# Transformer layer with latent and forget-gate attention and 64-expert routing

A Trainium2 kernel in Tile, and a series of changes to it. Each change is traced through the code, then its result is given.

The kernel runs one layer over 512 tokens: projections, two attention branches, an output projection into `acc`, a router and 64 experts. TensorE does the matrix products, many with operands split into `F32R` high and low parts, while VectorE, ScalarE and GpSimd share the elementwise work. The router scatters token numbers and gate weights into the DRAM `table`, and `load_slots` copies them into `tb`, one column for each tile of 128 expert slots. For each tile `fetch` gathers token rows, `turn` transposes them, `first` and `hide` form the hidden rows, `expert_out` writes the scaled result to `yH` and `yL`, and `combine` adds it to `acc` through a one-hot matmul. Semaphores and slot reuse are derived from the accesses of each tile, and `follow` adds scheduling edges.

## The inputs

The reference program's inputs, by name, type and shape:

~~~text
x: float32 [1, 512, 1024]
c: float32 [1, 1024]
positions: int32 [1, 512]
w_mod: float32 [1, 1024, 6144]
b_mod: float32 [1, 6144]
g_mix_norm: float32 [1, 1024]
w_in: float32 [1, 1024, 4008]
b_forget: float32 [1, 8]
g_q_lat: float32 [1, 256]
w_q_up: float32 [1, 256, 768]
g_kv_lat: float32 [1, 128]
w_kv_up: float32 [1, 128, 1024]
w_o_mla: float32 [1, 512, 1024]
w_o_fox: float32 [1, 512, 1024]
w_out: float32 [1, 1024, 1024]
g_ffn_norm: float32 [1, 1024]
w_router: float32 [1, 1024, 64]
b_router: float32 [1, 64]
w_exp_gate: float32 [1, 64, 1024, 256]
w_exp_up: float32 [1, 64, 1024, 256]
w_exp_down: float32 [1, 64, 256, 1024]
w_sh_gate: float32 [1, 1024, 256]
w_sh_up: float32 [1, 1024, 256]
w_sh_down: float32 [1, 256, 1024]
g_final: float32 [1024]
~~~

## The kernel

This version passes the check below. Parts that the changes do not touch are left out, as marked.

~~~python
import math
from contextlib import ExitStack
import numpy as np
import concourse.bass as bass
import concourse.tile as tile
from concourse import mybir
from concourse.bass import ds
F32 = mybir.dt.float32
F32R = mybir.dt.float32r
BF = mybir.dt.bfloat16
I32 = mybir.dt.int32
I16 = mybir.dt.int16
U32 = mybir.dt.uint32
AF = mybir.ActivationFunctionType
ALU = mybir.AluOpType
AX = mybir.AxisListType
PSUM = bass.MemoryType.PSUM
DRAM = bass.MemoryType.DRAM
D = 1024
S = 512
NT = S // 128
KD = D // 128
EPS = 1e-6
NEG = -1e30
MAGIC = 12582912.0
MAN, WB, LASTM = ["DVE", "Pool", "Activation"], 1, 1
WARM = 11, 26, 10
FILL = (3, 3, 4, 2, 2, 1)
SEEDED, LAG = 2, 2
GUB, KS, DLAG = 2, 6, 2
TG, NB, WIDE, NORD = 2, 2, 256, (0, 1)
SE = 1, 0, 3
PUSH, PUSH2 = (0, 1, 4), (0, 0, 2, 1)
EARLY = 1
SPL = (4, 7)
HOLD = 0
HREST = (1, 2, 3)
FOL = 1
SEQ = (((2, 3), ()), ((3, 3), ["n0"]), ((2, 2), ()), ((3, 2), ["s0", "n1", "r0"]), ((2, 1), ()), ((3, 1), ["s1", "p0", "r1"]),
       ((2, 0), ()), ((3, 0), ["n2", "n3", "c0", "p1", "s2", "s3", "c1", "r2", "p2", "c2", "r3", "h0", "p3", "c3"]))
SEQ = [(p, [(t[0], int(t[1])) for t in todo]) for p, todo in SEQ]
PW = {0: 3, 1: 3}
CHM, SOB, SOC = 0, 2, 2
ENTRY = "e1 g1 s0 s1 f0 u1 s2 s3 f1 s4 s5 s6 s7 s8 d1 e3 g3 u3"
BYACT, HALVES = 1, 2
MODS, GST, MODE = 2, 8, ["vvvvvvvv"] * 4
E0 = 4
UNITS = [3] * E0 + [4] + [3] * 10 + [2] * 41 + [1] * 8
def make_layout():
    small = [r for r in range(E0, 64) if UNITS[r] == 1]
    big = [r for r in range(E0, 64) if UNITS[r] > 2]
    mid = [r for r in range(E0, 64) if UNITS[r] == 2]
    head = [r for e in range(E0) for r in (e, small.pop(0))]
    spread = []
    for group in (big, mid):
# ... lines 56 to 58 left out
    for r in ranks:
        pieces, left = [], UNITS[r]
        while left:
            n = min(left, 4 - at % 4)
            pieces.append((at // 4, at % 4, n, UNITS[r] - left))
            at, left = at + n, left - n
        layout.append((r, pieces))
    assert at % 4 == 0
    return layout, at // 4
LAYOUT, TILES = make_layout()
def two_pi_parts():
    rest, parts = 2.0 * math.pi, []
    for _ in range(3):
        e = math.floor(math.log2(rest)) - 7
        q = math.floor(rest / 2.0 ** e) * 2.0 ** e
        parts.append(q)
        rest -= q
    return parts + [rest]
def build(ctx, tc, a, out, dbg=None):
    nc = tc.nc
    V, A, G, PE, SP = nc.vector, nc.scalar, nc.gpsimd, nc.tensor, nc.sync
    f = lambda ap: ap.bitcast(F32)
    def dump(name, ap):
        if dbg is not None and name in dbg:
            SP.dma_start(dbg[name], ap)
    def pool(name, bufs=1, stack=ctx, **kw):
        if kw.get("space") is not DRAM:
            kw["reuse_waits"] = "tile"
        return stack.enter_context(tc.tile_pool(name=name, bufs=bufs, **kw))
    const = pool("const")
    dram = pool("dram", space=DRAM)
    ident = const.tile([128, 128], F32, name="ident")
    G.memset(ident, 1.0)
    G.affine_select(ident, ident, [[1, 128]], ALU.is_equal, 0.0, base=0, channel_multiplier=-1)
    ones = const.tile([128, 128], F32, name="ones")
    G.memset(ones, 1.0)
    mh = const.tile([128, 4], F32, name="mh")
    G.memset(mh, -0.5)
    modd = dram.tile([6 * D], F32, name="modd")
# ... lines 98 to 100 left out
    identb = gp.tile([128, 128], BF, name="identb")
    V.tensor_copy(identb, ident)
    tri = gp.tile([128, 128], BF, name="tri")
    G.memset(tri, 0.0)
    G.affine_select(tri, tri, [[-1, 128]], ALU.is_ge, NEG, base=0, channel_multiplier=1)
    gates = [[gp.tile([128, S], F32, name=f"gate{j}{b}") for b in range(KD)] for j in range(2)]
    p1 = ExitStack()
    hpool = pool("hpool", stack=p1, side="right")
    hH = hpool.tile([128, KD, S], F32R, name="hH")
    hL = hpool.tile([128, KD, S], F32R, name="hL")
    cs = hpool.tile([128, 8, 32], F32, name="cs")
# ... lines 112 to 117 left out
    idle = o_p.tile([128, S], F32, name="idle", tag="oc")
    def warm(n):
        for _ in range(n):
            PE.matmul(idle[:, 0:128], ident, ident, start=True, stop=True)
    warm(WARM[0])
    def mm3(o, l, r, start, stop):
        PE.matmul(o, l[0], r[0], start=start, stop=False)
        PE.matmul(o, l[1], r[0], start=False, stop=False)
        return PE.matmul(o, l[0], r[1], start=False, stop=stop)
    def split(H, L, src, he, le):
        if he is A:
            A.copy(H, src)
        else:
            he.tensor_copy(H, src)
        return le.tensor_tensor(L, src, f(H), ALU.subtract)
# ... lines 133 to 137 left out
    def up_weights():
        wq = wup.tile([128, 2, 8, 96], F32, name="wq")
        SP.dma_start(wq, a["w_q_up"][0].rearrange("(k p) (h c) -> p k h c", p=128, c=96))
        wqH = wup.tile([128, 2, 8, 128], F32R, name="wqH")
        wqL = wup.tile([128, 2, 8, 128], F32R, name="wqL")
# ... lines 143 to 150 left out
        wk = wup.tile([128, 8, 128], F32, name="wk")
        SP.dma_start(wk, a["w_kv_up"][0].rearrange("p (h c) -> p h c", c=128))
        wkH = wup.tile([128, 2, 8, 64], F32R, name="wkH")
        wkL = wup.tile([128, 2, 8, 64], F32R, name="wkL")
# ... lines 155 to 158 left out
    def rope_tables():
        ropec = const.tile([128, 2], F32, name="ropec")
# ... lines 161 to 179 left out
    with ExitStack() as st:
        px = pool("px", 1, stack=st)
        crow = px.tile([128, 8], F32, name="crow")
        SP.dma_start(crow, a["c"].rearrange("o (p k) -> (o p) k", p=128))
        vec = px.tile([24, 128], F32, name="vec", tag="mk", bufs=2)
        SP.dma_start(vec[0:16], a["b_mod"][:, 0:2 * D].rearrange("o (r c) -> (o r) c", c=128))
        SP.dma_start(vec[16:24], a["g_mix_norm"].rearrange("o (r c) -> (o r) c", c=128))
        x = px.tile([128, NT, D], F32, name="x")
        wA = px.tile([128, KD, S], F32, name="wA")
        G.memset(wA[:, :, 456:512], 0.0)
        wG = wpool.tile([128, KD, 256], F32, name="wG", tag="raw")
        def load_k(k):
            w = px.tile([128, 8, 256], F32, name="wm", bufs=3)
# ... lines 193 to 204 left out
        ce = px.tile([128, 8], F32, name="ce")
# ... lines 206 to 210 left out
        sel4 = px.tile([128, 1], F32, name="sel4")
        V.tensor_reduce(sel4, ident[:, 0:128:32], AX.X, ALU.add)
        vps = tr_p.tile([128, S], F32, name="vps", tag="tr")
        PE.transpose(vps[:, 0:24], vec, ident[0:24, 0:24])
        vcol = px.tile([128, 24], F32, name="vcol")
# ... lines 216 to 218 left out
        heads = [mm_p.tile([128, S], F32, name=f"hd{j}", tag="mm") for j in range(3)]
        heads += [s_p.tile([128, S], F32, name=f"hd{j}", tag="s") for j in range(3, 5)]
        heads += [idle]
        ab = px.tile([128, 8, 2], F32, name="ab")
        mks, wks = {}, {}
        def mod_k(k):
            mp = tr_p.tile([128, S], F32, name="mp", tag="tr")
            for r in range(8):
                g = r % 4
                PE.matmul(mp[g * 32:(g + 1) * 32, 0:256], cs[:, r], wm[k][:, r], start=(r < 4), stop=(r >= 4))
            mks[k] = px.tile([128, 256], F32, name="mk", tag="mk", bufs=2)
            (A.copy if k else V.tensor_copy)(mks[k], mp[:, 0:256])
        def shift_k(k):
            mk = mks.pop(k)
            cp = tr_p.tile([128, S], F32, name="cp", tag="tr")
            for j in range(2):
                PE.matmul(cp[:, j:j + 1], mk[:, j * 128:(j + 1) * 128], sel4, start=True, stop=True)
            V.tensor_tensor(ab[:, k, 0:1], cp[:, 0:1], vcol[:, k:k + 1], ALU.add)
            V.tensor_scalar(ab[:, k, 1:2], cp[:, 1:2], vcol[:, 8 + k:9 + k], vcol[:, 16 + k:17 + k],
                            op0=ALU.add, op1=ALU.mult)
        def hidden_k(k):
            if k:
                shift_k(k)
            tp = tr_p.tile([128, S], F32, name="tp", tag="tr")
            for i in range(NT):
                PE.transpose(tp[:, i * 128:(i + 1) * 128], x[:, i, k * 128:(k + 1) * 128], ident)
            if k == 0:
                warm(WARM[2])
            h = wpool.tile([128, S], F32, name="h", tag="t2")
            V.tensor_scalar(h, tp, ab[:, k, 1:2], ab[:, k, 0:1], op0=ALU.mult, op1=ALU.add)
            split(hH[:, k], hL[:, k], h, A, V)
        def weights_k(k):
            H = px.tile([128, 768], F32R, name="wkH", bufs=2)
            L = px.tile([128, 768], F32R, name="wkL", tag="wkL", bufs=2)
            split(H[:, 0:512], L[:, 0:512], wA[:, k], A, V)
            split(H[:, 512:768], L[:, 512:768], wG[:, k], A, G)
            wks[k] = H, L
        def heads_k(k, js):
            H, L = wks[k]
            for j in js:
                c = slice(j * 128, (j + 1) * 128)
                mm3(heads[j], (H[:, c], L[:, c]), (hH[:, k], hL[:, k]), k == 0, k == KD - 1)
# ... lines 261 to 266 left out
        ssq = px.tile([128, NT], F32, name="ssq")
        rstd = px.tile([128, NT], F32, name="rstd")
        for i in range(NT):
            sq = px.tile([128, D], BF, name="sq", tag="wkL", bufs=2)
# ... lines 271 to 299 left out
    def w_chunk(c0, n=256):
        w = wpool.tile([128, KD, n], F32, name="w", tag="raw")
        SP.dma_start(w, wiv[:, :, c0:c0 + n])
        return w
    def w_split(src):
        H = wpool.tile([128, KD, 128], F32R, name="wH", tag="wH")
        L = wpool.tile([128, KD, 128], F32R, name="wL", tag="wL")
        split(H, L, src, A, V)
        return H, L
    def proj(W):
        o = mm_p.tile([128, S], F32, name="o", tag="mm")
        for k in range(KD):
            mm3(o, (W[0][:, k], W[1][:, k]), (hH[:, k], hL[:, k]), k == 0, k == KD - 1)
        return o
    def mod_steps():
        def close(q, ms):
            bm = wpool.tile([64, S], F32, name="bm", tag="t2")
# ... lines 317 to 319 left out
            if q == 4:
                gf = wpool.tile([64, S], F32, name="gf", tag="t2")
# ... lines 322 to 325 left out
            mp = mm_p.tile([128, S], F32, name="mp", tag="mm")
# ... lines 327 to 334 left out
        for q in range(2, 6):
            ms = modp.tile([128, D], F32, name="ms")
            for k in range(8):
                w = modp.tile([128, D], F32, name="w", bufs=3)
# ... lines 339 to 357 left out
    qT = mla.tile([96, 8, S], F32, name="qT")
    kT = mla.tile([96, 8, S], F32, name="kT")
    vm = mla.tile([128, NT, S], F32, name="vm")
    lat = pool("lat", 1, stack=lst)
    def gate_steps(tag):
        for j in range(2):
            for b in range(2 - 2 * j, KD):
                if b % 2 == 0:
                    wg = w_chunk(1960 + j * D + b * 128)
                W = w_split(wg[:, :, b % 2 * 128:b % 2 * 128 + 128])
                o = tag[0].tile([128, S], F32, name="o", tag=tag[1])
# ... lines 369 to 376 left out
    def fill(n):
        for _ in range(n):
            next(gate_iter, None)
    gq = const.tile([128, 2], F32, name="gq")
    SP.dma_start(gq, a["g_q_lat"].rearrange("o (k p) -> p (o k)", p=128))
    V.tensor_scalar(gq, gq, 1.0 / math.sqrt(96.0), None, op0=ALU.mult)
    gkv = const.tile([128, 1], F32, name="gkv")
    SP.dma_start(gkv, a["g_kv_lat"].rearrange("o p -> p o"))
    rf = lat.tile([128, S], F32, name="rf")
    sq = [lat.tile([128, S], F32, name=f"sq{j}") for j in range(3)]
# ... lines 387 to 394 left out
    ssum = tr_p.tile([128, S], F32, name="ssum", tag="tr")
    var = lat.tile([128, 2, 2 * NT], F32, name="var")
# ... lines 397 to 405 left out
    for m, (srcs, gain) in enumerate((([q0, q1], gq), ([kv0], gkv))):
        rs = tr_p.tile([128, S], F32, name="rs", tag="tr")
# ... lines 408 to 410 left out
        rsb = lat.tile([128, S], F32, name=f"rs{m}")
        A.copy(rsb, rs)
        for j, src in enumerate(srcs):
            y = sq[2 * m + j]
            H = lat.tile([128, S], F32R, name=f"nH{m}{j}")
            L = lat.tile([128, S], F32R, name=f"nL{m}{j}")
# ... lines 417 to 421 left out
    kp1 = wpool.tile([32, S], F32, name="kp1", tag="t2")
    kp2 = wpool.tile([32, S], F32, name="kp2", tag="t2")
# ... lines 424 to 428 left out
    def up_q(b):
        o = mm_p.tile([128, S], F32, name="o", tag="mm")
        for k in range(2):
            mm3(o, (wqH[:, k, b], wqL[:, k, b]), normed[k], k == 0, k == 1)
        return o
    for g in range(2):
        oa = up_q(4 + g)
        ob = up_q(6 + g)
        t1 = wpool.tile([128, S], F32, name="t1", tag="t2")
        t2 = wpool.tile([128, S], F32, name="t2", tag="t2")
# ... lines 439 to 444 left out
        for b in range(2 * g, 2 * g + 2):
# ... lines 446 to 448 left out
            o = mm_p.tile([128, S], F32, name="o", tag="mm")
# ... lines 450 to 453 left out
    for i in range(NT):
        o = mm_p.tile([128, S], F32, name="o", tag="mm")
# ... lines 456 to 462 left out
    bf = const.tile([128, 1], F32, name="bf")
    SP.dma_start(bf[64:72], a["b_forget"].rearrange("o h -> h o"))
    fg = lat.tile([128, S], F32, name="fg")
    fe = lat.tile([128, S], F32, name="fe")
# ... lines 467 to 474 left out
    cumF = lat.tile([128, S], F32, name="cumF")
    V.tensor_tensor_scan(cumF[fr], fe[fr], fg[fr], 0.0, ALU.mult, ALU.add)
    cumd = dram.tile([8, 6, S], F32R, name="cumd")
    cums = [lat.tile([128, S], F32R, name=f"cum{j}", tag=f"n{'HL'[j % 2]}0{j // 2}") for j in range(4)]
# ... lines 479 to 490 left out
    omH = omp.tile([128, 4, S], F32R, name="omH")
    omL = omp.tile([128, 4, S], F32R, name="omL")
    def attention(logits, v, oH, oL, att):
        for b in range(4):
            PT = {}
            for h in (2 * b, 2 * b + 1):
                P = []
                for i in range(NT):
                    n = (i + 1) * 128
                    sp = s_p.tile([128, S], F32, name="sp", tag="s")
# ... lines 501 to 503 left out
                    nm = att.tile([128, 3], F32, name="nm", tag="nm", bufs=6)
                    V.tensor_reduce(nm[:, 0:1], sp[:, :n], AX.X, ALU.max, negate=True)
                    p = att.tile([128, n], F32, name="p", tag=f"p{i}", bufs=1 if i == NT - 1 else 2)
# ... lines 507 to 510 left out
                for j in range(NT):
                    tp = tr_p.tile([128, S], F32, name="tp", tag="tr")
# ... lines 513 to 515 left out
                    pt = att.tile([128, m], F32, name="pt", tag=f"pt{j}", bufs=2)
# ... lines 517 to 521 left out
            oc = o_p.tile([128, S], F32, name="oc", tag="oc")
# ... lines 523 to 537 left out
    def mod_fill():
        for _ in range(MODS):
            next(steps, None)
    fst = ExitStack()
    fox = pool("fox", 1, stack=fst)
    qHL, kHH, qHd, kLd = (fox.tile([128, 8, S], F32R, name=n) for n in ("qHL", "kHH", "qHd", "kLd"))
    vf = fox.tile([128, NT, S], F32, name="vf")
# ... lines 545 to 566 left out
    for b in range(4):
# ... lines 568 to 571 left out
        vT = wpool.tile([128, S], F32, name="vT", tag="t2")
        A.copy(vT, o)
        tp = tr_p.tile([128, S], F32, name="tp", tag="tr")
# ... lines 575 to 583 left out
    def push():
        if late:
            late.pop(0)()
    def load_gu(slot, e, parts=1):
        gu = slots[slot][0].tile([128, 2, KD, 256], F32, name="gu", tag=f"gu{slot}")
        for k in range(0, KD, KD // parts):
            for j, src in enumerate((wegv, weuv)):
                v = src[e].rearrange("o (p k) f -> (o p) k f", k=KD)
                SP.dma_start(gu[:, j, k:k + KD // parts], v[:, k:k + KD // parts])
        return gu
    def load_dn(slot, e):
        dn = slots[slot][1].tile([128, 2, D], F32, name="dn", tag=f"dn{slot}")
        SP.dma_start(dn, wedv[e].rearrange("o (p j) n -> (o p) j n", j=2))
        return dn
    def load_expert(slot, e, parts=1, now=True):
        gu = slots[slot][0].tile([128, 2, KD, 256], F32, name="gu", tag=f"gu{slot}")
        dn = slots[slot][1].tile([128, 2, D], F32, name="dn", tag=f"dn{slot}")
# ... lines 601 to 619 left out
    of = slots[1][0].tile([128, 2, 4, S], F32R, name="of", tag="gu1")
# ... lines 621 to 624 left out
    def branch_raw(wo, j, b):
        raw[j, b] = wo.tile([128, 4, 128], F32, name="w", tag="raw")
        SP.dma_start(raw[j, b], wov[j][:, :, b * 128:b * 128 + 128])
    def branch_split(wo, j, b, he=A):
        wH = wo.tile([128, 4, 128], F32R, name="wH", tag="wH")
        wL = wo.tile([128, 4, 128], F32R, name="wL", tag="wL")
        split(wH, wL, raw[j, b], he, G)
        return wH, wL
# ... lines 633 to 636 left out
    first_raw = slots[1][1].tile([128, 4, 4, 128], F32, name="first_raw", tag="dn1")
    shared = load_expert(0, None)
    gfe = wo.tile([128, D], F32, name="gfe", bufs=1)
# ... lines 640 to 646 left out
    def branch(wo, j, b, oH, oL):
        if (j, b) not in raw:
            branch_raw(wo, j, b)
        wH, wL = parts.pop((j, b), None) or branch_split(wo, j, b)
        o = mm_p.tile([128, S], F32, name="o", tag="mm")
        for k in range(4):
            mm3(o, (wH[:, k], wL[:, k]), (oH[:, k], oL[:, k]), k == 0, k == 3)
        V.scalar_tensor_tensor(gates[j][b], gates[j][b], 1.0, o, op0=ALU.add, op1=ALU.mult)
    for b in range(EARLY):
        branch(wo, 0, b, omH, omL)
    def fox_logits(h):
        r = slice(0, 128 if h % 2 else 68)
        return [(qHL[:, h], kHH[:, h]), (qHd[r, h], kLd[r, h])]
# ... lines 660 to 670 left out
    mg = [wpb.tile([128, 2, KD, 256], F32R, name="mg0", tag="gu3")]
    mg = [(mg[0][:, 0], mg[0][:, 1]),
          [wpb.tile([128, KD, 256], F32R, name=f"mg1{t}", tag=t) for t in ("dn4", "dn5")]]
    wraw = wpb.tile([128, KD, 256], F32, name="wraw", tag="dn3")
    def out_raw(c):
        for h in (slice(0, 4), slice(4, 8)):
            SP.dma_start(wraw[:, h], owv[:, h, c * 256:c * 256 + 256])
    def out_split(c):
        w = slots[4 + c % 2][0].tile([128, 2, KD, 256], F32R, name="wo", tag=f"gu{4 + c % 2}")
        for h in (slice(0, 4), slice(4, 8)):
            split(w[:, 0, h], w[:, 1, h], wraw[:, h], A, V)
        return w[:, 0], w[:, 1]
# ... lines 683 to 704 left out
    NE, STRIDE, FAR = 64, 640, 1 << 20
    keep = pool("keep")
    acc = keep.tile([128, NT, D], F32, name="acc")
    gfb = gmb = keep.tile([128, D], F32, name="gmb")
    ab2 = keep.tile([128, 2, KD], F32, name="ab2")
    hs = keep.tile([128, 2, S], F32, name="hs")
    tb = keep.tile([128, TILES + 1, 2], I32, name="tb")
    h2d = dram.tile([S, D], F32, name="h2d")
    nst = ExitStack()
    np_ = pool("np", 1, stack=nst)
    rt = pool("rt", 1, stack=nst)
    h2T = np_.tile([128, KD, S], F32, name="h2T")
    st2 = np_.tile([128, 2, NT], F32, name="st2")
    bc = lambda ap, n=D: bass.AP(tensor=ap.tensor, offset=ap.offset, ap=[[0, 128], [1, n]])
    wr = rt.tile([128, KD, NE], F32, name="wr")
    brow = rt.tile([128, NE], F32, name="brow")
    iota_e = rt.tile([128, NE], F32, name="iota_e")
    G.iota(iota_e, pattern=[[1, NE]], base=0, channel_multiplier=0, allow_small_or_imprecise_dtypes=True)
    low8 = rt.tile([128, 8, 8], I32, name="low8")
    G.memset(low8, 1)
    G.affine_select(low8, low8, [[1, 8], [-1, 8]], ALU.is_gt, 0, base=0, channel_multiplier=0)
    onesb = rt.tile([128, 128], BF, name="onesb")
    G.memset(onesb, 1.0)
    before = rt.tile([128, 128], BF, name="before")
    G.affine_select(before, onesb, [[1, 128]], ALU.is_gt, 0.0, base=0, channel_multiplier=-1)
    ecol = rt.tile([128, 1], F32, name="ecol")
    G.iota(ecol, pattern=[[0, 1]], base=0, channel_multiplier=1, allow_small_or_imprecise_dtypes=True)
    tokid = rt.tile([128, NT], I32, name="tokid")
    G.iota(tokid, pattern=[[128, NT]], base=0, channel_multiplier=1)
    pays = [rt.tile([128, 6, 2], I32, name=f"pay{i}") for i in range(NT)]
    for i in range(NT):
        G.tensor_copy(pays[i][:, :, 0], tokid[:, i:i + 1].to_broadcast([128, 6]))
    pairs = rt.tile([128, NE], F32, name="pairs")
    G.tensor_tensor(pairs, ident[:, 0:NE], ident[:, NE:2 * NE], ALU.add)
    sel = rt.tile([128, NT, NE], BF, name="sel")
    table = dram.tile([NE * STRIDE, 2], I32, name="table")
    empty = rt.tile([128, 64, 2], I32, name="empty")
    G.memset(empty[:, :, 0], FAR)
    G.memset(empty[:, :, 1], 0)
    scat = []
    np2 = pool("np2", 1, stack=nst)
# ... lines 746 to 764 left out
    for q in range(5):
        SP.dma_start(table.rearrange("(p q r) c -> q p r c", p=128, q=5)[q], empty)
    SP.dma_start(brow, bc(a["b_router"][0], NE))
    SP.dma_start(wr, a["w_router"][0].rearrange("(p k) e -> p k e", k=KD))
    last = [None]
    def follow(second, first):
        tc.add_manual_dep(second.ins, first.ins.name, mybir.DependencyInfo(
            mybir.DependencyClass.NoSync, mybir.DependencyReason.DATA), reason="the order on the engine")
    def out_proj(i, c, W):
        t = slice(i % 2 * 128, i % 2 * 128 + 128)
        mH, mL = mg[i // 2]
        n = slice(c * 256, c * 256 + 256)
        o = mm_p.tile([128, S], F32, name="o", tag="mm")
        for k in range(KD):
            last[0] = mm3(o[:, :256], (mH[:, k, t], mL[:, k, t]), (W[0][:, k], W[1][:, k]), k == 0, k == KD - 1)
        tt = np2.tile([128, 256], F32, name="tt")
        V.tensor_tensor(tt, o[:, :256], gmb[:, n], ALU.mult)
        (G if i < 2 else V).tensor_tensor(acc[:, i, n], acc[:, i, n], tt, ALU.add)
    def modulate(eng, out, src, k):
        if eng is A:
            A.activation(out, src, AF.Identity, bias=ab2[:, 1, k:k + 1], scale=ab2[:, 0, k:k + 1])
        else:
            V.tensor_scalar(out, src, ab2[:, 0, k:k + 1], ab2[:, 1, k:k + 1], op0=ALU.mult, op1=ALU.add)
    def norm2(i):
        t = slice(i * 128, (i + 1) * 128)
        h2p = np2.tile([128, KD, 128], F32, name="h2p", bufs=2)
        A.activation(h2p.rearrange("p k f -> p (k f)"), acc[:, i], AF.Square, accum_out=st2[:, 0, i:i + 1])
        V.tensor_scalar(st2[:, 0, i:i + 1], st2[:, 0, i:i + 1], 1.0 / D, EPS, op0=ALU.mult, op1=ALU.add)
        pows[i] = G.tensor_tensor(st2[:, 1, i:i + 1], st2[:, 0, i:i + 1], mh[:, 0:1], ALU.pow)
        V.tensor_scalar(h2p.rearrange("p k f -> p f k"), acc[:, i].rearrange("p (f k) -> p f k", k=KD),
                        st2[:, 1, i:i + 1], None, op0=ALU.mult)
        SP.dma_start(h2d[t], h2p.rearrange("p k f -> p (k f)"))
        for g in range(2):
            tp = tr_p.tile([128, S], F32, name="tp", tag="tr")
            for k in range(4):
                PE.transpose(tp[:, k * 128:(k + 1) * 128], h2p[:, g * 4 + k], ident)
            for k in range(4):
                modulate(V if i > 2 and k % 2 else A, h2T[:, g * 4 + k, t], tp[:, k * 128:(k + 1) * 128], g * 4 + k)
    r_ = lambda shape, dt, name: rt.tile(shape, dt, name=name)
    scores, picks, places, pows = {}, {}, {}, {}
    def score(i):
        t = slice(i * 128, (i + 1) * 128)
        lg = mm_p.tile([128, S], F32, name="lg", tag="mm")
        for k in range(KD):
            g = slice(k % 2 * NE, k % 2 * NE + NE)
            PE.matmul(lg[g, :128], wr[:, k], h2T[:, k, t], start=(k < 2), stop=(k >= KD - 2))
        lgT = rt.tile([128, 128], F32, name="lgT")
        A.copy(lgT, lg[:, :128])
        lg = mm_p.tile([128, S], F32, name="lg", tag="mm")
        PE.matmul(lg[:, :NE], lgT, pairs, start=True, stop=True)
        sc = rt.tile([128, NE], F32, name="sc", bufs=2)
        A.activation(sc, lg[:, :NE], AF.Exp, scale=-1.0)
        scores[i] = sc
    def route(i):
        sc = scores.pop(i)
        V.tensor_scalar(sc, sc, 1.0, None, op0=ALU.add)
        V.reciprocal(sc, sc)
        ch = r_([128, 8, 8], F32, "ch")
        V.tensor_tensor(ch, sc.rearrange("p (g e) -> p g e", e=8), brow.rearrange("p (g e) -> p g e", e=8), ALU.add)
        g8 = r_([128, 8, 8], F32, "g8")
        for g in range(8):
# ... lines 826 to 835 left out
        V.tensor_reduce(gr, ahead, AX.X, ALU.add)
        kept = r_([128, 8], I32, "kept")
        V.tensor_scalar(kept, gr, float(4) - 0.5, None, op0=ALU.is_lt)
        chm = rt.tile([128, 8, 8], F32, name="chm")
# ... lines 840 to 846 left out
        ixf = rt.tile([128, 8], F32, name="ixf", bufs=2)
        V.tensor_copy(ixf, ix)
        oh = rt.tile([128, 6, NE], BF, name="oh", bufs=2)
        V.tensor_tensor(oh, iota_e[:, None, :].to_broadcast([128, 6, NE]),
                        ixf[:, 0:6, None].to_broadcast([128, 6, NE]), ALU.is_equal)
        with nc.allow_low_precision(reason="zeros and ones"):
            V.tensor_reduce(sel[:, i], oh.rearrange("p j e -> p e j"), AX.X, ALU.add)
        ohs = r_([128, 6, NE], F32, "ohs")
        V.tensor_tensor(ohs, oh, sc[:, None, :].to_broadcast([128, 6, NE]), ALU.mult)
        g6 = r_([128, 2, 6], F32, "g6")
        V.tensor_reduce(g6[:, 0], ohs, AX.X, ALU.add)
        gsum = r_([128, 2], F32, "gsum")
        V.tensor_reduce(gsum[:, 0:1], g6[:, 0], AX.X, ALU.add)
        V.reciprocal(gsum[:, 1:2], gsum[:, 0:1])
        pay = pays[i]
        V.tensor_scalar(f(pay[:, :, 1]), g6[:, 0], gsum[:, 1:2], 2.5, op0=ALU.mult, op1=ALU.mult)
        picks[i] = oh, ixf, pay
    def place(i):
        oh, ixf, pay = picks.pop(i)
        pos = mm_p.tile([128, S], F32, name="pos", tag="mm")
        for q in range(i):
            m = PE.matmul(pos[:, :NE], onesb, sel[:, q], start=(q == 0), stop=False)
            if q == 0 and FOL:
                follow(m, last[0])
        m = PE.matmul(pos[:, :NE], before, sel[:, i], start=(i == 0), stop=True)
        if FOL:
            follow(m, last[0])
        ohs = r_([128, 6, NE], F32, "ohs")
        g6 = r_([128, 2, 6], F32, "g6b")
        V.tensor_tensor(ohs, oh, pos[:, None, :NE].to_broadcast([128, 6, NE]), ALU.mult)
        V.tensor_reduce(g6[:, 1], ohs, AX.X, ALU.add)
        adr = rt.tile([128, 6], I32, name=f"adr{i}")
        V.scalar_tensor_tensor(adr, ixf[:, 0:6], float(STRIDE), g6[:, 1], op0=ALU.mult, op1=ALU.add)
        places[i] = adr, pay
    def scatter(i):
        adr, pay = places.pop(i)
        for j in range(6):
            d = G.indirect_dma_start(out=table, out_offset=bass.IndirectOffsetOnAxis(ap=adr[:, j:j + 1], axis=0),
                                     in_=pay[:, j], in_offset=None)
            if i in PW:
                follow(d, pows[PW[i]])
            for e in scat:
                tc.declare_no_dep(d.ins, e.ins, reason="every entry has its own row")
            scat.append(d)
    wsg, wsd = shared
    def shared_in(g, blocks=range(2)):
        t = slice(g * 256, g * 256 + 256)
        for b in blocks:
            og = s_p.tile([128, S], F32, name="og", tag="s")
            ou = s_p.tile([128, S], F32, name="ou", tag="s")
            for j, o in ((0, og), (1, ou)):
                for k in range(KD):
                    m = PE.matmul(o[:, :256], wsg[:, j, k, b * 128:(b + 1) * 128], h2T[:, k, t],
                                  start=(k == 0), stop=(k == KD - 1))
                    if k == 0 and g == 0 and 2 * b + j >= HOLD:
                        follow(m, last[0])
            A.activation(hs[:, b, t], og[:, :256], AF.Tanh, scale=0.5)
            V.scalar_tensor_tensor(hs[:, b, t], hs[:, b, t], 1.0, og[:, :256], op0=ALU.add, op1=ALU.mult)
            V.scalar_tensor_tensor(hs[:, b, t], hs[:, b, t], 0.5, ou[:, :256], op0=ALU.mult, op1=ALU.mult)
    def shared_out(rows):
        for i in rows:
            for n in range(2):
                o = mo_p.tile([128, S], F32, name="so", tag="y")
                for b in range(2):
                    PE.matmul(o, hs[:, b, i * 128:(i + 1) * 128], wsd[:, b, n * 512:(n + 1) * 512],
                              start=(b == 0), stop=(b == 1))
                c = slice(n * 512, n * 512 + 512)
                V.tensor_tensor(acc[:, i, c], acc[:, i, c], o, ALU.add)
# ... lines 915 to 927 left out
    krow = rt.tile([128, NE], F32, name="krow")
    V.tensor_scalar(krow, iota_e, -1.0, float(NE - 1), op0=ALU.mult, op1=ALU.add)
    V.tensor_scalar(krow[:, 0:E0], krow[:, 0:E0], 1e6, None, op0=ALU.add)
    kcol = rt.tile([128, 1], F32, name="kcol")
    G.tensor_scalar(kcol, ecol, -1.0, float(NE - 1), op0=ALU.mult, op1=ALU.add)
    G.tensor_scalar(kcol[0:E0], kcol[0:E0], 1e6, None, op0=ALU.add)
    cr = mm_p.tile([128, S], F32, name="cr", tag="mm")
    cc = mm_p.tile([128, S], F32, name="cc", tag="mm")
# ... lines 936 to 939 left out
    cnt = rt.tile([NE, 4], F32, name="cnt")
    rowk = rt.tile([128, NE], F32, name="rowk")
# ... lines 942 to 944 left out
    cmpk = rt.tile([NE, NE], F32, name="cmpk")
    V.scalar_tensor_tensor(cmpk, rowk[0:NE], cnt[:, 1:2], ones[0:NE, 0:NE], op0=ALU.is_gt, op1=ALU.mult,
                           accum_out=cnt[:, 2:3])
    ohr = rt.tile([NE, NE], F32, name="ohr")
    V.tensor_scalar(ohr, iota_e[0:NE], cnt[:, 2:3], None, op0=ALU.is_equal)
    pm = mm_p.tile([128, S], F32, name="pm", tag="mm")
    PE.matmul(pm[0:1, :NE], ecol[0:NE], ohr, start=True, stop=True)
    sched = keep.tile([1, 2, NE], I32, name="sched")
    V.tensor_copy(sched[:, 0], pm[0:1, :NE])
    V.tensor_scalar(sched[:, 1], pm[0:1, :NE], float(STRIDE), None, op0=ALU.mult)
    ovr = rt.tile([NE, 8], F32, name="ovr")
    ov2 = rt.tile([NE, 2, NE], F32, name="ov2")
# ... lines 957 to 966 left out
    nbb = rt.tile([NE, 1], BF, name="nbb")
    V.tensor_copy(nbb, ovr[:, 2:3])
    ob = mm_p.tile([128, S], F32, name="ob", tag="mm")
# ... lines 970 to 978 left out
    om = mm_p.tile([128, S], F32, name="om", tag="mm")
    PE.matmul(om[0:1, 0:NE], ecol[0:NE], ov2[:, 0], start=True, stop=True)
    om2 = mm_p.tile([128, S], F32, name="om2", tag="mm")
    PE.matmul(om2[0:1, 0:NE], ones[0:NE, 0:1], ov2[:, 1], start=True, stop=True)
    om3 = mm_p.tile([128, S], F32, name="om3", tag="mm")
    PE.matmul(om3[0:1, 0:1], ones[0:NE, 0:1], ovr[:, 2:3], start=True, stop=True)
    over = keep.tile([1, 2, NE], I32, name="over")
    nover = keep.tile([1, 1], I32, name="nover")
# ... lines 987 to 1000 left out
    xg = [work.tile([128, D], F32, name=f"xg{j}") for j in range(2)] + [hs.rearrange("p b t -> p (b t)")]
    for j in range(2):
        G.memset(xg[j], 0.0)
    iota_t = work.tile([128, S], I16, name="iota_t")
# ... lines 1005 to 1008 left out
    def load_slots(q):
        rank, pieces = LAYOUT[q]
        o = rank * STRIDE if rank < E0 else SP.value_load(sched[0:1, 1, rank:rank + 1], min_val=0,
                                                          max_val=(NE - 1) * STRIDE)
        for T, u, n, r in pieces:
            src = table[o + r * 32:o + (r + n) * 32] if rank < E0 else table[ds(o + r * 32, n * 32)]
            SP.dma_start(tb[u * 32:(u + n) * 32, T], src)
    tail = [q for q, (_, pieces) in enumerate(LAYOUT) if pieces[-1][0] == TILES - 1]
    def get_expert(q):
        if q not in WT:
            rank = LAYOUT[q][0]
            e = ds(SP.value_load(sched[0:1, 0, rank:rank + 1], min_val=0, max_val=NE - 1), 1)
            where[q] = free.pop(0)
            WT[q] = [load_gu(where[q], e, 2 if q == NE - 1 else 1), None]
            late.append((q, e))
            while len(late) > DLAG and late[0][0] not in tail:
                next_dn()
        return WT[q]
    def next_dn():
        q, e = late.pop(0)
        WT[q][1] = load_dn(where[q], e)
    def fetch(T, x):
        G.indirect_dma_start(out=x, out_offset=None, in_=h2d,
                             in_offset=bass.IndirectOffsetOnAxis(ap=tb[:, T, 0:1], axis=0),
                             bounds_check=S - 1, oob_is_err=False)
        tokf = work.tile([128, 1], F32, name="tokf", bufs=6)
        G.tensor_copy(tokf, tb[:, T, 0:1])
        return tokf
    def turn(x, xT, parts=range(2)):
        for g in parts:
            tp = mo_p.tile([128, S], F32, name="tp", tag="tr")
            for k in range(4):
                PE.transpose(tp[:, k * 128:(k + 1) * 128], x[:, (g * 4 + k) * 128:(g * 4 + k + 1) * 128], ident)
            for k in range(4):
                modulate(V if g else A, xT[:, g * 4 + k], tp[:, k * 128:(k + 1) * 128], g * 4 + k)
    def new_xT():
        return work.tile([128, KD, 128], F32, name="xT")
    def first(groups, xT, ks=range(KD), gu=None):
        if gu is None:
            gu = mo_p.tile([128, S], F32, name="gu", tag="gu", bufs=GUB)
        for part in groups:
            for k in ks:
                for lo, n, (w, _) in part:
                    last[0] = PE.matmul(gu[lo:lo + n], xT[:, k, lo:lo + n], w[:, :, k], start=(k == 0),
                                        stop=(k == KD - 1))
        return gu,
    def hide(gu):
        hid = work.tile([128, 256], F32, name="hid")
        A.activation(hid, gu[:, 0:256], AF.Silu)
        V.tensor_tensor(hid, hid, gu[:, 256:512], ALU.mult)
        return hid
    def turn_hidden(hid):
        tp = mo_p.tile([128, S], F32, name="tp", tag="ht", bufs=1)
        hv = hid.rearrange("p (f j) -> p j f", j=2)
        for j in range(2):
            PE.transpose(tp[:, j * 128:(j + 1) * 128], hv[:, j], ident)
        hT = work.tile([128, 2, 128], F32, name="hT")
        A.copy(hT, tp[:, 0:256].rearrange("p (j t) -> p j t", j=2))
        return hT
    def spread(tokf):
        oht = work.tile([128, S], F32R, name="oht", bufs=2)
        V.tensor_scalar(oht, iota_t, tokf, None, op0=ALU.is_equal)
        yH = work.tile([128, D], F32R, name="yH", bufs=2)
        yL = work.tile([128, D], F32R, name="yL", bufs=2)
        return oht, yH, yL
    def expert_out(n, T, ents, hT, state, wide=512):
        _, yH, yL = state
        c = slice(n * 512, n * 512 + 512)
        y = mo_p.tile([128, S], F32, name="y", tag="y")
        for j in range(2):
            for lo, m, (_, w) in ents:
                last[0] = PE.matmul(y[lo:lo + m], hT[:, j, lo:lo + m], w[:, j, c], start=(j == 0), stop=(j == 1))
        ys = work.tile([128, S], F32, name="ys")
        blocks = [slice(b, b + wide) for b in range(0, 512, wide)]
        for b in blocks:
            V.scalar_tensor_tensor(ys[:, b], y[:, b], f(tb[:, T, 1:2]), gfb[:, c][:, b], op0=ALU.mult, op1=ALU.mult)
        return [split(yH[:, c][:, b], yL[:, c][:, b], ys[:, b], A, V) for b in blocks]
    def tile_work(T, ents, xT, tokf, middle=(), hidden=None):
        hid = hidden or hide(*first([ents], xT))
        for fn in middle[:1]:
            fn()
        hT = turn_hidden(hid)
        for fn in middle[1:2]:
            fn()
        while any(w[1] is None for _, _, w in ents):
            next_dn()
        state = spread(tokf)
        for n in range(2):
            expert_out(n, T, ents, hT, state)
            for fn in middle[2 + n:3 + n]:
                fn()
        return state
    def combine(state, rows=range(NT), tags=(("cb", 1), ("y", 2), ("y", 2)), cols=(slice(0, 512), slice(512, 1024))):
        at = 0
        for c in cols:
            for i in rows:
                tag, bufs = tags[at % len(tags)]
                at += 1
                o = mo_p.tile([128, S], F32, name="o", tag=tag, bufs=bufs)
                for q, (oht, yH, yL) in enumerate(state):
                    m = PE.matmul(o, oht[:, i * 128:(i + 1) * 128], yH[:, c], start=(q == 0), stop=False)
                    PE.matmul(o, oht[:, i * 128:(i + 1) * 128], yL[:, c], start=False, stop=(q == len(state) - 1))
                d = V.tensor_tensor(acc[:, i, c], acc[:, i, c], o, ALU.add)
        return m, d
    AHEAD, seen = 9, set()
    def tile_ents(T):
        ents = []
        for q, (rank, pieces) in enumerate(LAYOUT):
            for t, u, n, r in pieces:
                if t == T:
                    if q not in seen:
                        seen.add(q)
                        if q:
                            free.append(where[q - 1])
                        if q + AHEAD < NE:
                            load_slots(q + AHEAD)
                    w = get_expert(q)
                    while n:
                        m = 2 if u % 2 == 0 and n >= 2 else 1
                        ents.append((u * 32, m * 32, w))
                        u, n = u + m, n - m
        return ents
    assert not late
    toks = {}
    for step, q in ((t[0], int(t[1])) for t in ENTRY.split()):
# ... lines 1134 to 1137 left out
        elif step == "e":
            where[q], rank = free.pop(0), LAYOUT[q][0]
            e = ds(SP.value_load(sched[0:1, 0, rank:rank + 1], min_val=0, max_val=NE - 1), 1)
            gu = slots[where[q]][0].tile([128, 2, KD, 256], F32, name="gu", tag=f"gu{where[q]}")
# ... lines 1142 to 1150 left out
    def turn_next(T, parts):
        if parts[0] == 0:
            todo[T] = tile_ents(T), new_xT()
        turn(xg[T % 3], todo[T][1], parts)
        if parts[-1] == 1 and T + 3 < TILES:
            toks[T + 3] = fetch(T + 3, xg[T % 3])
# ... lines 1157 to 1167 left out
    for T in range(TILES - 1):
        ents, xT = todo.pop(T)
        pair = []
        if T % 2 == 0:
            pair, full = full, []
        ahead, more = T + 1 < TILES - 1, T + 2 < TILES
        if ahead:
            gu, = first([todo[T + 1][0]], todo[T + 1][1], range(KS))
        box = []
        def rest():
            if ahead:
                first([todo[T + 1][0]], todo[T + 1][1], range(KS, KD), gu)
                box.append(hide(gu))
            if more:
                turn_next(T + 2, (0,))
            if pair:
                combine(pair)
        middle = lambda: None, rest, lambda: more and turn_next(T + 2, (1,))
        full.append(tile_work(T, ents, xT, toks.pop(T), middle, hidden=hidden))
        hidden = box.pop() if box else None
        if T == TILES - 4:
            SP.dma_start(gfin[0:1], a["g_final"].rearrange("(o n) -> o n", o=1))
            for c in halves:
                o = mo_p.tile([128, S], F32, name="gfo", tag="y")
# ... lines 1192 to 1194 left out
    T = TILES - 1
    ents, xT = todo.pop(T)
    late_dn = []
    for q, e in late:
        WT[q][1] = slots[where[q]][1].tile([128, 2, D], F32, name="dn", tag=f"dn{where[q]}")
# ... lines 1200 to 1204 left out
    fs = work.tile([128, 2, NT], F32, name="fs")
    outr = out[0].rearrange("(i p) d -> p i d", p=128)
    groups = [ents[i:i + TG] for i in range(0, len(ents), TG)]
    hid = hide(*first(groups, xT))
    sums = []
    def seed(n):
        for _ in range(n):
            i = len(sums)
            tag, bufs = (("tr", 2), ("tr", 2), ("cb", 1), ("gu", GUB))[i]
            sums.append(mo_p.tile([128, S], F32, name="fo", tag=tag, bufs=bufs))
            follow(PE.matmul(sums[i], ident, acc[:, i, halves[1]], start=True, stop=False), last[0])
    seed(SE[0])
    hT = turn_hidden(hid)
    state = spread(toks.pop(T))
    seed(SE[1])
    expert_out(0, T, ents, hT, state)
    seed(SE[2])
    outs = [xg[T % 3], xg[(T - 1) % 3]]
    outs += [work.tile([128, D], F32, name="yo", tag=tag, bufs=n) for tag, n in (("xT", 1), ("yH", 2))]
    def square(i, n, src):
        return A.activation(outs[i][:, halves[n]], src, AF.Square, scale=1.0 / 32.0, accum_out=fs[:, n, i:i + 1])
    for i in range(NT):
        if i == NB:
            lows = expert_out(1, T, ents, hT, state, WIDE)
        m, d = combine([state], [i], ((("ht", 1), ("gu", GUB), ("ht", 1), ("y", 2))[i],), halves[:1])
        if i < NB:
            square(i, 0, acc[:, i, halves[0]])
        else:
            follow(m, last[0])
            follow(d, lows[-1])
    oht, yH, yL = state
    for i in range(NT):
        t, c = slice(i * 128, (i + 1) * 128), halves[1]
        PE.matmul(sums[i], oht[:, t], yH[:, c], start=False, stop=False)
        PE.matmul(sums[i], oht[:, t], yL[:, c], start=False, stop=True)
        if i >= NB:
            square(i, 0, acc[:, i, halves[0]])
        sq = square(i, 1, sums[i])
# ... lines 1243 to 1252 left out
    def finish_more(state):
        ys = [xg[(TILES - 1) % 3], xg[(TILES - 2) % 3]]
        ys += [work.tile([128, D], F32, name="yo", tag=tag, bufs=n) for tag, n in (("xT", 1), ("yH", 2))]
        def scale(i):
            A.activation(ys[i], acc[:, i], AF.Square, accum_out=fs[:, 0, i:i + 1])
            G.tensor_scalar(fs[:, 0, i:i + 1], fs[:, 0, i:i + 1], 1.0 / D, EPS, op0=ALU.mult, op1=ALU.add)
            G.tensor_tensor(fs[:, 1, i:i + 1], fs[:, 0, i:i + 1], mh[:, 0:1], ALU.pow)
        def store(i):
            V.scalar_tensor_tensor(ys[i], acc[:, i], fs[:, 1, i:i + 1], gfin, op0=ALU.mult, op1=ALU.mult)
            SP.dma_start(outr[:, i], ys[i])
# ... lines 1263 to 1279 left out
_INS = ['x', 'c', 'positions', 'w_mod', 'b_mod', 'g_mix_norm', 'w_in', 'b_forget', 'g_q_lat', 'w_q_up', 'g_kv_lat',
        'w_kv_up', 'w_o_mla', 'w_o_fox', 'w_out', 'g_ffn_norm', 'w_router', 'b_router', 'w_exp_gate', 'w_exp_up',
        'w_exp_down', 'w_sh_gate', 'w_sh_up', 'w_sh_down', 'g_final']
def shape_constants():
    inv = np.power(np.float32(10000.0), -np.arange(16, dtype=np.float32) / np.float32(16)).astype(np.float32)
    r = np.arange(128)
    rope = np.stack([inv[r % 16], np.where(r % 32 < 16, -1.0, 1.0)], axis=1).astype(np.float32)
    return {"rope_c": rope}
def make(arrays, dbg=None):
    import concourse.bacc as _bacc
    nc = _bacc.Bacc("TRN2", target_bir_lowering=False, num_devices=1)
    args = {}
    for name, v in arrays.items():
        args[name] = nc.dram_tensor(f"in_{name}_dram", v.shape, mybir.dt.from_np(v.dtype), kind="ExternalInput").ap()
    out = nc.dram_tensor("out_0_dram", (1, S, D), F32, kind="ExternalOutput").ap()
    dbg = {k: nc.dram_tensor(f"dbg_{k}", s, d, kind="ExternalOutput").ap() for k, (s, d) in (dbg or {}).items()}
    with tile.TileContext(nc) as tc:
        with ExitStack() as ctx:
            build(ctx, tc, args, out, dbg)
    return nc
def kernel(**inputs):
    from concourse.bass_utils import run_bass_kernel_spmd as _run
    arrays = {n: np.ascontiguousarray(inputs[n]) for n in _INS}
    arrays.update(shape_constants())
    nc = make(arrays)
    r = _run(nc, [{f"in_{n}_dram": v for n, v in arrays.items()}], core_ids=[0])
    return r.results[0]["out_0_dram"]
~~~

## The check

Each version is built for the chip and then run in the instruction-level simulator with its race detector on. The run must end, and the outputs must be finite and agree with the reference within bounds. A version can fail by a data race (a PSUM bank conflict among them), a semaphore race, a deadlock, NaN or inf, wrong values, a read of memory that it has not written, or a refusal by the build. The simulator fills memory that was never written with NaN and refuses most reads of bytes that still belong to an earlier tile. Tile gives a tile its slot at its first write; tiles of one tag take their slots in the order in which the code first writes them, while other ready work may be reordered; a deadlock over slots is found when the kernel is built.

## Change 1, to the kernel above

~~~diff
--- before.py
+++ after.py
@@ -27,7 +27,7 @@
 WARM = 11, 26, 10
 FILL = (3, 3, 4, 2, 2, 1)
 SEEDED, LAG = 2, 2
-GUB, KS, DLAG = 2, 6, 2
+GUB, KS, DLAG = 2, 4, 2
 TG, NB, WIDE, NORD = 2, 2, 256, (0, 1)
 SE = 1, 0, 3
 PUSH, PUSH2 = (0, 1, 4), (0, 0, 2, 1)
@@ -738,7 +738,7 @@
     G.tensor_tensor(pairs, ident[:, 0:NE], ident[:, NE:2 * NE], ALU.add)
     sel = rt.tile([128, NT, NE], BF, name="sel")
     table = dram.tile([NE * STRIDE, 2], I32, name="table")
-    empty = rt.tile([128, 64, 2], I32, name="empty")
+    empty = rt.tile([128, 64, 2], I32, name="empty", tag="lgT")
     G.memset(empty[:, :, 0], FAR)
     G.memset(empty[:, :, 1], 0)
     scat = []
@@ -766,7 +766,7 @@
         SP.dma_start(table.rearrange("(p q r) c -> q p r c", p=128, q=5)[q], empty)
     SP.dma_start(brow, bc(a["b_router"][0], NE))
     SP.dma_start(wr, a["w_router"][0].rearrange("(p k) e -> p k e", k=KD))
-    last = [None]
+    last = [None, None]
     def follow(second, first):
         tc.add_manual_dep(second.ins, first.ins.name, mybir.DependencyInfo(
             mybir.DependencyClass.NoSync, mybir.DependencyReason.DATA), reason="the order on the engine")
@@ -801,7 +801,7 @@
             for k in range(4):
                 modulate(V if i > 2 and k % 2 else A, h2T[:, g * 4 + k, t], tp[:, k * 128:(k + 1) * 128], g * 4 + k)
     r_ = lambda shape, dt, name: rt.tile(shape, dt, name=name)
-    scores, picks, places, pows = {}, {}, {}, {}
+    scores, picks, places, pows, chosen = {}, {}, {}, {}, []
     def score(i):
         t = slice(i * 128, (i + 1) * 128)
         lg = mm_p.tile([128, S], F32, name="lg", tag="mm")
~~~

The change lowers `KS` from 6 to 4, gives `empty` the tag `lgT` in `rt`, and adds a second entry to `last` and a list `chosen`. Two things are to be checked: whether every DMA that fills `table` from `empty` has read it before `lgT` is first written in that slot, and whether both calls of `first` still form one complete accumulation in `gu`.

`empty` is `[128, 64, 2]` I32 and `lgT` is `[128, 128]` F32, so each takes 512 bytes per partition in the one slot that `rt` gives the tag. The two memsets of `empty` are the first writes under it. The five DMAs of `for q in range(5)` each read the whole tile. `A.copy(lgT, lg[:, :128])` stands in `score`, which is defined below that loop, so it follows all five reads in code order. The slot is released only when every access of `empty` is complete, and the copy waits for that release. The DMAs need the memsets and nothing that `lgT` feeds, so no circle closes.

For tile `T + 1`, `first` runs `k` 0 to 3 with `start=(k == 0)`. `rest` passes the same `gu` with `k` 4 to 7 and `stop=(k == KD - 1)`, where `KD` is 8. Each row block gets eight products, one start and one stop. Between the calls `turn_hidden` writes tag `ht`, another bank, and `hide(gu)` comes after `k` = 7. `last[0]` keeps its place, and `chosen` issues no instruction.

Verdict: it passes the check.

Result: the version passed the check.

## Change 2, to the kernel above

~~~diff
--- before.py
+++ after.py
@@ -1032,13 +1032,15 @@
                              in_offset=bass.IndirectOffsetOnAxis(ap=tb[:, T, 0:1], axis=0),
                              bounds_check=S - 1, oob_is_err=False)
         tokf = work.tile([128, 1], F32, name="tokf", bufs=6)
-        G.tensor_copy(tokf, tb[:, T, 0:1])
+        follow(G.tensor_copy(tokf, tb[:, T, 0:1]), last[0])
         return tokf
+    turned = [None]
     def turn(x, xT, parts=range(2)):
         for g in parts:
             tp = mo_p.tile([128, S], F32, name="tp", tag="tr")
             for k in range(4):
-                PE.transpose(tp[:, k * 128:(k + 1) * 128], x[:, (g * 4 + k) * 128:(g * 4 + k + 1) * 128], ident)
+                turned[0] = PE.transpose(tp[:, k * 128:(k + 1) * 128], x[:, (g * 4 + k) * 128:(g * 4 + k + 1) * 128],
+                                         ident)
             for k in range(4):
                 modulate(V if g else A, xT[:, g * 4 + k], tp[:, k * 128:(k + 1) * 128], g * 4 + k)
     def new_xT():
@@ -1112,7 +1114,7 @@
         return m, d
     AHEAD, seen = 9, set()
     def tile_ents(T):
-        ents = []
+        ents, more = [], []
         for q, (rank, pieces) in enumerate(LAYOUT):
             for t, u, n, r in pieces:
                 if t == T:
~~~

The change makes the copy into `tokf` in `fetch` follow `last[0]`, records the latest transpose of `turn` in `turned`, and adds a list `more` to `tile_ents`. Two things are to be checked: whether `last[0]` holds an earlier-issued instruction at every call of `fetch`, and whether the NoSync edge from TensorE to GpSimd leaves the waits guarding `tb` and `tokf` complete and free of a cycle.

`last[0]` is set in `out_proj`, `first` and `expert_out`, each time to the TensorE matmul just issued. `place` already calls `follow(m, last[0])` with `FOL` equal to 1, and `follow` reads `first.ins.name`, so `last[0]` is an instruction before the slots that `fetch` needs are placed. In the main loop `turn_next(T + 2, (1,))` runs as the third entry of `middle`, after `expert_out(0, ...)`, so `last[0]` is then a matmul of tile `T`. The edge always points backward in the code.

`follow` records a `NoSync` dependency, which orders scheduling and replaces no semaphore. The copy still waits for the DMA that wrote `tb[:, T, 0:1]`, and `spread` still waits for the copy, since both come from tracked accesses. `tokf` has 6 slots. Iteration `T` fetches tile `T + 5`, which reuses the slot of tile `T - 1`, and `spread` read that one an iteration earlier. The named matmul needs no `tokf` of tile `T + 5`, so no circle closes. `turned` stores a reference, and `more` is local to `tile_ents`.

Verdict: it passes the check.

Result: the version passed the check.

## Change 3, to the kernel above

~~~diff
--- before.py
+++ after.py
@@ -27,8 +27,8 @@
 WARM = 11, 26, 10
 FILL = (3, 3, 4, 2, 2, 1)
 SEEDED, LAG = 2, 2
-GUB, KS, DLAG = 2, 6, 2
-TG, NB, WIDE, NORD = 2, 2, 256, (0, 1)
+GUB, KS, DLAG = 2, 4, 2
+TG, NB, WIDE, NORD = 2, 4, 256, (0, 1)
 SE = 1, 0, 3
 PUSH, PUSH2 = (0, 1, 4), (0, 0, 2, 1)
 EARLY = 1
~~~

The change lowers `KS` from 6 to 4 and raises `NB` from 2 to 4. Two things are to be checked: whether the two calls of `first` on one `gu` together cover each `k` once, from start to stop, and whether the `halves[1]` columns of the last tile's `yH` and `yL` are written before the matmuls into `sums` read them.

`first` for tile `T + 1` runs `range(KS)`, which is `k` 0 to 3, and `rest` runs `range(KS, KD)`, which is 4 to 7, on the same `gu`. The start falls at `k` = 0 and the stop at `k` = 7, so each product is accumulated once and this place holds.

`NT = S // 128` is 4, so the last tile's `for i in range(NT)` takes `i` from 0 to 3. `lows = expert_out(1, T, ents, hT, state, WIDE)` stands under `if i == NB`, and with `NB` at 4 that is never true. Every `i` takes the branch `if i < NB`, so `lows[-1]` is not reached and the build goes on.

`expert_out` fills only `slice(n * 512, n * 512 + 512)`. The call with `n` = 0 wrote columns 0 to 511 and gave `yH` one of its two slots. Columns 512 to 1023 still hold bytes of the earlier `yH` in that slot. After the loop, at `i` = 0, `PE.matmul(sums[i], oht[:, t], yH[:, c], start=False, stop=False)` with `c = halves[1]` reads them. A chip would add another tile's rows to these tokens.

Verdict: it reads memory that it has not written, or goes out of bounds.

Result: the version read memory that it had not written, or went out of bounds.

~~~text
RuntimeError: Attempt to read data for sbuf tensor yH_9664 (id: 1060) accessed memory that's potentially conflicting with
  - yH_9465 (line 1071, 
~~~

## Change 4, to the kernel above

~~~diff
--- before.py
+++ after.py
@@ -27,7 +27,7 @@
 WARM = 11, 26, 10
 FILL = (3, 3, 4, 2, 2, 1)
 SEEDED, LAG = 2, 2
-GUB, KS, DLAG = 2, 6, 2
+GUB, KS, DLAG = 2, 4, 2
 TG, NB, WIDE, NORD = 2, 2, 256, (0, 1)
 SE = 1, 0, 3
 PUSH, PUSH2 = (0, 1, 4), (0, 0, 2, 1)
~~~

The change lowers `KS` from 6 to 4, so the first call of `first` for the next tile takes four values of `k` and the call in `rest` takes the other four. Two things are to be checked: whether the two calls cover each `k` once with one start and one stop per output region, and whether nothing else writes that `gu` buffer's bank between them.

`first` loops over `ks` and issues one matmul per entry with `start=(k == 0)` and `stop=(k == KD - 1)`, where `KD` is 8. The call before `tile_work` takes `k` 0 to 3, and the one in `rest` takes 4 to 7 with the same `gu`. Each entry thus gets eight products, one start and one stop. Entries are 32 rows, or 64 rows when `u` is even and at least two units are left, so each owns whole quadrants. The Trainium skill's page "PSUM — Partial Sum Buffer" states that a first matmul clears written-bits only in its bank and the quadrants it writes, so one entry's start leaves the others alone.

A `gu` tile is `[128, S]` F32, one 2 KiB bank, and the tag has `GUB` = 2 slots. Between the calls `tile_work` runs the empty `middle[0]` and `turn_hidden`, which writes tag `ht`, a different bank. `hide(gu)` reads after `k` = 7. In `rest` the second call also precedes `turn_next(T + 2, (0,))`, so `xT` of tile `T + 1` is read in full before the next `xT` is written.

Verdict: it passes the check.

Result: the version passed the check.

## Change 5, on top of change 4

~~~diff
--- before.py
+++ after.py
@@ -1008,9 +1008,13 @@
     order.__enter__()
     def load_slots(q):
         rank, pieces = LAYOUT[q]
+        if all(T == 0 for T, *_ in pieces):
+            return
         o = rank * STRIDE if rank < E0 else SP.value_load(sched[0:1, 1, rank:rank + 1], min_val=0,
                                                           max_val=(NE - 1) * STRIDE)
         for T, u, n, r in pieces:
+            if T == 0:
+                continue
             src = table[o + r * 32:o + (r + n) * 32] if rank < E0 else table[ds(o + r * 32, n * 32)]
             SP.dma_start(tb[u * 32:(u + n) * 32, T], src)
     tail = [q for q, (_, pieces) in enumerate(LAYOUT) if pieces[-1][0] == TILES - 1]
@@ -1028,7 +1032,7 @@
         q, e = late.pop(0)
         WT[q][1] = load_dn(where[q], e)
     def fetch(T, x):
-        G.indirect_dma_start(out=x, out_offset=None, in_=h2d,
+        last[0] = G.indirect_dma_start(out=x, out_offset=None, in_=h2d,
                              in_offset=bass.IndirectOffsetOnAxis(ap=tb[:, T, 0:1], axis=0),
                              bounds_check=S - 1, oob_is_err=False)
         tokf = work.tile([128, 1], F32, name="tokf", bufs=6)
~~~

The change makes `load_slots` skip every piece of tile 0 and makes `fetch` store its indirect DMA in `last[0]`. Two things are to be checked: whether the rows of `tb[:, 0]` are written by some other instruction before `fetch` and `expert_out` read them, and whether each later `follow` that takes `last[0]` still names an instruction it can validly be ordered behind.

In the version it starts from, `load_slots` fills `tb[u * 32:(u + n) * 32, T]` for every piece, tile 0 included. Now `if T == 0: continue` drops each DMA for tile 0, and a `q` whose pieces all lie there returns at once. The diff adds no other write of that column. Pieces of later tiles still write `tb`, which gives it its slot, so `tb[:, 0]` keeps the bytes of whatever tile held that memory before.

The main loop takes `toks.pop(T)` at `T` = 0, so a `fetch` for tile 0 has to run. Its `G.indirect_dma_start` takes row offsets from `tb[:, T, 0:1]`, ahead of the copy into `tokf` and of the gate weights in `expert_out`. That offset read meets the unwritten column first. On a chip, stale words would serve as token numbers.

Storing the DMA in `last[0]` does no harm. In the last tile `first(groups, xT)` sets `last[0]` to a matmul before `seed(SE[0])` uses it, and `expert_out` sets it again before `follow(m, last[0])`. Each edge names an instruction issued earlier.

Verdict: it reads memory that it has not written, or goes out of bounds.

Result: the version read memory that it had not written, or went out of bounds.

~~~text
RuntimeError: Attempt to read data for sbuf tensor tb_3452 (id: 496) accessed memory that's potentially conflicting with
  - gate13_89 (line 106, 
~~~
